# A change to a kernel

A Trainium2 kernel in raw Bass. Each change is traced through the code before it is run; then its result is given, and at the end why.

## The inputs

From the reference program:

~~~python
D_MODEL = 1024
BATCH = 1
SEQ = 512
DEPTH = 2
MEM_LEN = 256
N_EVEN = (DEPTH + 1) // 2
N_ODD = DEPTH // 2
MIX_WIDTH = D_MODEL
EPS = 1e-6
Q_BLOCK = 128
HGRN_DIM = 128
HGRN_WIDTH = MIX_WIDTH // 2
HGRN_HEADS = HGRN_WIDTH // HGRN_DIM
HGRN_CHUNK = 64
DIFF_WIDTH = MIX_WIDTH - HGRN_WIDTH
DIFF_HEADS = 4
DIFF_V_DIM = DIFF_WIDTH // DIFF_HEADS
DIFF_QK_DIM = DIFF_V_DIM // 2
FOX_WIDTH = MIX_WIDTH // 2
FOX_HEADS = 8
FOX_DIM = FOX_WIDTH // FOX_HEADS
CONV_CH = MIX_WIDTH - FOX_WIDTH
CONV_WIDTH = 31
XATTN_HEADS = 4
XATTN_DIM = D_MODEL // XATTN_HEADS
D_FF = 2816
EVEN_IN = 4 * HGRN_WIDTH + 3 * DIFF_WIDTH
EVEN_SPLITS = [HGRN_WIDTH, 2 * HGRN_WIDTH, 3 * HGRN_WIDTH, 4 * HGRN_WIDTH,
               4 * HGRN_WIDTH + DIFF_WIDTH, 4 * HGRN_WIDTH + 2 * DIFF_WIDTH]
ODD_IN = 3 * FOX_WIDTH + FOX_HEADS + 2 * CONV_CH
ODD_SPLITS = [FOX_WIDTH, 2 * FOX_WIDTH, 3 * FOX_WIDTH, 3 * FOX_WIDTH + FOX_HEADS,
              3 * FOX_WIDTH + FOX_HEADS + CONV_CH]
~~~

The reference program's inputs, by name, type and shape:

~~~text
x: float32 [1, 512, 1024]
mem: float32 [1, 256, 1024]
ffn_norm_pre: float32 [2, 2, 1024]
ffn_norm_post: float32 [2, 2, 1024]
ffn_w_gate: float32 [2, 2, 1024, 2816]
ffn_w_up: float32 [2, 2, 1024, 2816]
ffn_w_down: float32 [2, 2, 2816, 1024]
mix_norm_pre: float32 [2, 1024]
mix_norm_post: float32 [2, 1024]
even_w_in: float32 [1, 1024, 3584]
even_w_out: float32 [1, 1024, 1024]
hgrn_lb_logits: float32 [1, 512]
hgrn_norm_g: float32 [1, 512]
diff_lambda: float32 [1, 4, 64]
diff_norm_g: float32 [1, 512]
odd_w_in: float32 [1, 1024, 2568]
odd_w_out: float32 [1, 1024, 1024]
fox_f_bias: float32 [1, 8]
conv_w: float32 [1, 31, 512]
conv_b: float32 [1, 512]
conv_ln_g: float32 [1, 512]
conv_ln_b: float32 [1, 512]
xattn_norm_pre: float32 [2, 1024]
xattn_norm_post: float32 [2, 1024]
mem_norm_g: float32 [2, 1024]
xattn_w_q: float32 [2, 1024, 1024]
xattn_w_kv: float32 [2, 1024, 2048]
xattn_w_o: float32 [2, 1024, 1024]
~~~

## The kernel

This version passes the check below. Parts that the changes do not touch are left out, as marked.

~~~python
import math
from collections import Counter
import numpy as np
import concourse.bass as bass
from concourse import mybir
D = 1024
SEQ = 512
MEM = 256
FF = 2816
DEPTH = 2
assert (DEPTH + 1) // 2 == 1
P = 128
KT = D // P
# ... lines 14 to 17 left out
GC = 512
PK = 2
RAW_SLOTS = 4
SPLIT_SLOTS = 4
# ... lines 22 to 28 left out
QUADS = 3
# ... lines 30 to 33 left out
WOVEN_UNITS = ("B11", "T1", "T2", "B21", "T3", "B22", "T4")
WOVEN_SUMS = ("T1", "T2", "T3", "T4")
WOVEN_CORNERS = ("B11", "B12", "B22", "B21")
WOVEN_BY_DMA = ("B11", "B21", "B22")
# ... lines 38 to 52 left out
def stages():
    out = []
    def ffn(l, j):
        for n, (_, ng) in enumerate(FF_GROUPS):
            out.append(("gate_up", l, (j, n), ng, KT // PK))
            if n < len(FF_GROUPS) - 1:
                out.append(("quads", l, (j, n), 1, len(quad_pieces())))
            else:
                out.append(("down", l, (j, n), 2, ng))
    for l in range(DEPTH):
        ffn(l, 0)
        out.append(("even_in", l, None, 7, 4) if l % 2 == 0 else ("odd_in", l, None, 6, 4))
        late = l % 2
        out.append(("kv", l, None, KV_GROUPS - late, 2))
        out.append(("mix_out", l, "late_kv" if late else None, 2, 4))
        out.append(("xq", l, None, 2, 4))
        out.append(("xo", l, None, 2, 4))
        ffn(l, 1)
    return out
EVEN_COLS = [("a_f", 512), ("a_q", 0), ("a_g", 1536), ("a_i", 1024), ("b_q", 2048), ("b_k", 2560), ("b_v", 3072)]
ODD_COLS = [("d_g", 2056), ("c_f", 1536), ("d_a", 1544), ("c_q", 0), ("c_k", 512), ("c_v", 1024)]
TOKEN_MAJOR = ("a_i", "b_v", "c_v")
LEVELS = [64, 32, 16, 8, 4, 2, 1]
# ... lines 76 to 82 stand in the diff
    LAM_INIT = 0.8 - 0.6 * math.exp(-0.3 * 0)
    FLOAT = 4
    top = [(int(nc.sbuf_base) + 511) // 512 * 512]
    def place(name, shape, dt=f32, at=None, size=FLOAT):
        n = (int(np.prod(shape[1:])) * size + 31) // 32 * 32
        if at is None:
            at = top[0]
            top[0] += n
        assert at + n <= nc.sbuf_usable_end, (name, at + n - nc.sbuf_usable_end)
        return nc.alloc_sbuf_tensor_at(name, shape, dt, offset=at)
# ... lines 93 to 97 left out
    h = place("h", [P, TT, D])
    s_hi = place("s_hi", [P, 4, 4, HALF], f32r, h_at)
    y_at = top[0]
    y = place("y", [P, KT, SEQ])
    y_rows = place("y_rows", [P, TT, D], f32, y_at)
    corner_sums = place("corner_sums", [P, 4, 4, HALF], f32, y_at)
    x_at = top[0]
    xhi = place("xhi", [P, KT, SEQ], f32r)
    xlo = place("xlo", [P, KT, SEQ], f32r)
    raw = place("raw", [P, RAW_SLOTS, PK, GC])
    whi = place("whi", [P, SPLIT_SLOTS, PK, GC], f32r)
# ... lines 109 to 114 stand in the diff
    h_scratch = place("h_scratch", [P, D], f32, ring_at + D * FLOAT)
    rsb_at = top[0]
    rsb = place("rsb", [P, SEQ])
    c22 = place("c22", [P, 2, HALF], f32, rsb_at)
    ident = place("ident", [P, P])
# ... lines 120 to 200 left out
    pT_hi = [place(f"pT_hi{n}", [P, 2, 2 * MT, HALF], f32r, at(c)) for n, c in enumerate((NB, 10240))]
    pT_lo = [place(f"pT_lo{n}", [P, 2, 2 * MT, HALF], f32r, at(c)) for n, c in enumerate((3 * NB, 12288))]
    xv_hi = [place(f"xv_hi{n}", [P, MT, D], f32r, at(c)) for n, c in enumerate((7 * NB + 1024, 0))]
    xv_lo = [place(f"xv_lo{n}", [P, MT, D], f32r, at(c)) for n, c in enumerate((4 * NB, UN))]
    xq_hi = place("xq_hi", [P, TT, SEQ], f32r, y_at)
    xk_hi = place("xk_hi", [P, TT, MEM], f32r, y_at + NB * FLOAT)
    xq_lo = [place(f"xq_lo{n}", [P, TT, SEQ], f32r, at(c)) for n, c in enumerate((5 * NB, UN + NB))]
    xk_lo = [place(f"xk_lo{n}", [P, TT, MEM], f32r, at(c)) for n, c in enumerate((2 * NB, UN + 5 * NB + 3072))]
    PS = nc.alloc_psum_tensor("ps", [P, 8, 512], f32)
    flat = lambda t: t.rearrange("p a b -> p (a b)")
# ... lines 211 to 213 left out
    blocks_of = lambda b0, b1: PS[:, b0:b1, :].rearrange("p a (b j) -> p (a b) j", j=P)
    def sem(name):
        return nc.alloc_semaphore(name)
    x_loaded = [sem("first_half_loaded"), sem("second_half_loaded")]
    mem_loaded, rows_loaded, rest_loaded, small_loaded, stored = map(sem, (
# ... lines 219 to 225 stand in the diff
    bank_free = [sem("even_banks_free"), sem("odd_banks_free")]
    vector_step, scalar_step, pool_step = map(sem, ("vector_step", "scalar_step", "pool_step"))
    consts_ready, tables_ready, vec_ready, rest_ready, mem_squared, mem_scaled, memT_ready, lam_exp = map(sem, (
        "consts_ready", "tables_ready", "vec_ready", "rest_ready", "mem_squared", "mem_scaled", "memT_ready", "lam_exp"))
    transposed, x_transposed, post_gain_loaded, post_gain_used = map(sem, (
        "transposed", "x_transposed", "post_gain_loaded", "post_gain_used"))
    h_ready, xhi_ready, xlo_ready, m_hi_ready, m_lo_ready = map(sem, (
        "h_ready", "xhi_ready", "xlo_ready", "m_hi_ready", "m_lo_ready"))
    h_squared, ring_squared, ring_summed = map(sem, ("h_squared", "ring_squared", "ring_summed"))
    var_ready, rstd_ready, rstd_in_split, mean_ready, spread_ready, spread_used = map(sem, (
        "var_ready", "rstd_ready", "rstd_in_split", "mean_ready", "spread_ready", "spread_used"))
    pre_gain_loaded, rows_gained = sem("pre_gain_loaded"), sem("rows_gained")
    gate_scaled, up_scaled, gate_silu, product_ready, sums_ready, mid_hi_ready, mid_lo_ready = map(sem, (
        "gate_scaled", "up_scaled", "gate_silu", "product_ready", "sums_ready", "mid_hi_ready", "mid_lo_ready"))
    w11_loaded, w12_loaded, w21_loaded, combined, product_done, product_read, product_copied = map(sem, (
        "w11_loaded", "w12_loaded", "w21_loaded", "combined", "product_done", "product_read", "product_copied"))
    tile_done, y_ready, y_squared, proj_ready, v_ready, y_mixed = map(sem, (
        "tile_done", "y_ready", "y_squared", "proj_ready", "v_ready", "y_mixed"))
    scores_ready, negmax_ready, exp_done, probs_ready = map(sem, (
        "scores_ready", "negmax_ready", "exp_done", "probs_ready"))
    probsT_ready, probsT_copied, o_ready, o_copied = map(sem, (
        "probsT_ready", "probsT_copied", "o_ready", "o_copied"))
    head_scaled, kv_copied, recip_ready = sem("head_scaled"), sem("kv_copied"), sem("recip_ready")
    half_read = sem("half_read")
    squares_added = sem("squares_added")
    pT_hi_ready, pT_lo_ready, xv_hi_ready, xv_lo_ready = map(sem, (
        "pT_hi_ready", "pT_lo_ready", "xv_hi_ready", "xv_lo_ready"))
    xk_hi_ready, xk_lo_ready, xq_hi_ready, xq_lo_ready = map(sem, (
        "xk_hi_ready", "xk_lo_ready", "xq_hi_ready", "xq_lo_ready"))
    softplus_ready, level_diff, level_exp, level_ready, level_scores, level_merged = map(sem, (
        "softplus_ready", "level_diff", "level_exp", "level_ready", "level_scores", "level_merged"))
    decay_ready, cross_ready, cross_scores, cross_copied, cum_ready, cum_hi_ready, cum_lo_ready = map(sem, (
        "decay_ready", "cross_ready", "cross_scores", "cross_copied", "cum_ready", "cum_hi_ready", "cum_lo_ready"))
    sigmoid_ready, conv_ready, conv_added, conv_summed, conv_centred, conv_scaled = map(sem, (
        "sigmoid_ready", "conv_ready", "conv_added", "conv_summed", "conv_centred", "conv_scaled"))
    y_silu, cv_scaled = sem("y_silu"), sem("cv_scaled")
    input_var_ready, input_rstd_ready, rows_scaled = map(sem, ("input_var_ready", "input_rstd_ready", "rows_scaled"))
    STAGES = stages()
    R21, R22, R11, R12 = range(4)
# ... lines 265 to 270 stand in the diff
    SCALED_AT = [n + 2 for n in SPREAD_AT]
    HI_AT = [n + 1 for n in SCALED_AT[:4]]
    ADDED = 4
    TOKENS = [slice(0, HALF), slice(HALF, SEQ)]
# ... lines 275 to 286 left out
    def group_pieces(kind, g, n, arg=None, l=0):
# ... lines 288 to 290 left out
        return sum(group_pieces(kind, g, n, arg, l) for g in range(ng))
# ... lines 292 to 296 left out
    def gain_of(kind, l, arg):
        return {"even_in": MIX_PRE, "odd_in": MIX_PRE, "xq": X_PRE}[kind] + l * KT if kind != "gate_up" else \
            FFN_PRE + (2 * l + arg[0]) * KT
    def ends_sublayer(kind, arg):
        return kind in ("mix_out", "xo", "down")
    def post_gain_rows(kind, l, arg):
        if kind == "down":
            return A["ffn_norm_post"][l, arg[0]:arg[0] + 1]
        return A["mix_norm_post" if kind == "mix_out" else "xattn_norm_post"][l:l + 1]
# ... lines 306 to 309 left out
    def opens(n_stage):
        return n_stage + 1 < len(STAGES)
    def tile(t):
        return slice(t * P, (t + 1) * P)
# ... lines 314 to 349 stand in the diff
        eng.wait_ge(raw_full[n % RAW_SLOTS], 32 * (n // RAW_SLOTS + 1))
    pass_of = {base: k for k, (base, _, _) in enumerate(passes)}
    units_at = {base + i: (k, units) for k, (base, _, _) in enumerate(passes) for i, units in enumerate(quad_pieces())}
    READS = ["P1", "P2", "P5", "P6", "P3a", "P3b", "P7a", "P7b", "P4a", "P4b"]
# ... lines 354 to 357 left out
    def product_out(k, name):
        pairs = sum(opening(i) for i in range(k))
        if opening(k) and name in COPIES:
            return product_copied, len(COPIES) * pairs + 1 + COPIES.index(name)
        own = [n for n in READS if not (opening(k) and n in COPIES)]
        return product_read, len(READS) * k - len(COPIES) * pairs + 1 + own.index(name)
# ... lines 364 to 383 left out
    for kind, l, arg, ng, n in STAGES:
# ... lines 385 to 394 left out
    class Engine:
# ... lines 396 to 399 left out
        def run(self, ins, s=None, n=1):
            s = self.chain if s is None else s
            self.made[s.name] += n
            ins.then_inc(s, n)
            self.last = (s, self.made[s.name])
        def own(self):
            self.eng.wait_ge(*self.last)
        def await_(self, s, n=1):
            self.seen[s.name] += n
            self.eng.wait_ge(s, self.seen[s.name])
        def release_banks(self):
            self.eng.wait_ge(*self.last).then_inc(bank_free[self.group % 2], 1)
        def group_done(self):
            self.eng.wait_ge(pieces_used, self.piece + SPLIT_SLOTS)
# ... lines 414 to 420 left out
    def _(sp):
        def load_x(half):
            sp.dma_start(h[:, 2 * half:2 * half + 2, :],
                         A["x"][0][half * HALF:(half + 1) * HALF].rearrange("(t p) d -> p t d", p=P)).then_inc(x_loaded[half], 16)
        def load_rest():
            r = 0
            for name in ("mem_norm_g", "hgrn_norm_g", "diff_norm_g", "conv_b", "conv_ln_g", "conv_ln_b"):
                src = A[name].rearrange("l (k p) -> (l k) p", p=P)
                sp.dma_start(rows[r:r + src.shape[0], 1, :], src).then_inc(rest_loaded, 16)
                r += src.shape[0]
            sp.dma_start(rows[0:CONV_W * CONV_T, 2, :],
                         A["conv_w"][0].rearrange("w (c p) -> (w c) p", p=P)).then_inc(rest_loaded, 16)
            sp.dma_start(mem_in[:], A["mem"][0].rearrange("(t p) d -> p t d", p=P)).then_inc(mem_loaded, 16)
            sp.dma_start(lam_in[:], A["diff_lambda"].broadcast_to([P, 4, 64])).then_inc(small_loaded, 16)
            with nc.allow_non_contiguous_dma("eight biases, one to a partition"):
                sp.dma_start(fbias[:, 0:1], A["fox_f_bias"].rearrange("o h -> h o")).then_inc(small_loaded, 16)
# ... lines 437 to 444 stand in the diff
            base, _, q0 = passes[k]
            w = A["ffn_w_down"][l, j]
            if k == 0:
                sp.wait_ge(memT_ready, 1)
            else:
                await_lo(sp, passes[k - 1][0] + len(quad_pieces()) - 1)
                if q0 == 0:
                    sp.wait_ge(pieces_used, base - 4 * FF_GROUPS[0][1] + 1 + SPLIT_SLOTS)
            for n in corners:
                t, loaded, odd, c0 = ((w11, w11_loaded, 1, 0), (w12, w12_loaded, 1, GC), (w21, w21_loaded, 0, 0))[n]
                for q in range(QUADS):
                    k0 = (2 * (q0 + q) + odd) * P
                    sp.dma_start(t[:, q, :], w[k0:k0 + P, c0:c0 + GC]).then_inc(loaded, 16)
        def last_corner(w, k0, n):
            def halves(slot):
                for i in range(n):
                    yield raw[:, slot, i, :], w[k0 + 2 * i * P:k0 + (2 * i + 1) * P, GC:D]
# ... lines 462 to 477 left out
        def four_rows(w, k0, c0):
            def halves(slot):
                dst = raw[:, slot].rearrange("p a (b n) -> p (a b) n", n=256)
# ... lines 481 to 484 left out
        def forget_rows(w, c0):
            def halves(slot):
                dst = raw[:, slot].rearrange("p a (b n) -> p (a b) n", n=P)
# ... lines 488 to 490 left out
            return halves
        def keep_h():
            kept[0] += 1
            sp.wait_ge(rows_scaled, TT * kept[0])
# ... lines 495 to 505 stand in the diff
            first_piece = piece
            if kind == "gate_up":
                j, n = arg
                g0 = FF_GROUPS[n][0]
                after = piece + stage_pieces(kind, l, arg, ng, np_)
                for g in range(ng):
                    for kp in range(4):
# ... lines 513 to 516 left out
                        if loads == RAW_SLOTS:
                            load_rest()
                        if woven(kind, l, arg, g):
                            w = A["ffn_w_gate" if WOVEN_CORNERS[kp][2] == "1" else "ffn_w_up"][l, j]
# ... lines 521 to 564 left out
            if ends_sublayer(kind, arg):
                sp.wait_ge(pieces_used, first_piece + 1 + SPLIT_SLOTS)
                if ended:
                    sp.wait_ge(post_gain_used, ended)
                if kind == "down" and scaled_rows("gate_up", l, arg):
                    restore_h()
                sp.dma_start(post_gain[:], post_gain_rows(kind, l, arg).broadcast_to([P, D])).then_inc(post_gain_loaded, 16)
                ended += 1
                if opens_scaled(n_stage):
                    _, l_next, (j_next, _), _, _ = STAGES[n_stage + 1]
                    sp.dma_start(pre_gain[:], A["ffn_norm_pre"][l_next, j_next:j_next + 1].broadcast_to([P, D])).then_inc(pre_gain_loaded, 16)
        assert piece == total_pieces
        parts = [(t, 0, D) for t in range(TT - 1)] + [(TT - 1, 0, D // 2), (TT - 1, D // 2, D)]
        for n, (t, c0, c1) in enumerate(parts):
            sp.wait_ge(h_ready, TT * (ended - 1) + n + 1)
            sp.dma_start(out[0, t * P:(t + 1) * P, c0:c1], h[:, t, c0:c1]).then_inc(stored, 16)
        sp.wait_ge(stored, 16 * len(parts))
    @block.gpsimd
    def _(pool):
# ... lines 584 to 591 left out
        E.run(g.memset(neg_half[:], -0.5))
        on_diagonal(ident[:], [[-1, P]])
        E.own()
        pool.wait_ge(*E.last).then_inc(consts_ready, 1)
        def power(n, c0=0, to=rstd, of=var):
# ... lines 597 to 604 stand in the diff
        def make_tables():
            on_diagonal(head_sel_f[:], [[-1, FOX_HEADS], [0, P]])
            on_diagonal(ident_bf[:], [[-1, P]])
            E.run(g.iota(position[:], pattern=[[1, SEQ]], base=0, channel_multiplier=0,
                         allow_small_or_imprecise_dtypes=True))
# ... lines 610 to 618 left out
            for n, L in enumerate(LEVELS):
# ... lines 620 to 632 left out
        for n_stage, (kind, l, arg, ng, np_) in enumerate(STAGES):
# ... lines 634 to 673 left out
    def _(act):
        E = Engine(act, scalar_step)
        a = nc.scalar.activation
        def split(n):
            slot = n % SPLIT_SLOTS
            if raw_of[n] is None:
                split_units(n, slot)
                return
            from_slot = raw_of[n] % RAW_SLOTS
            if n in sum_at:
                act.wait_ge(corners_summed, sum_at[n][0])
# ... lines 685 to 692 stand in the diff
                return
            hi, full = piece_rows(whi, slot, len(gains)), piece_rows(raw, from_slot, len(gains))
# ... lines 695 to 700 stand in the diff
            for i, (name, q) in enumerate(units):
                if name == "B11":
                    act.wait_ge(w11_loaded, loaded_corners(k))
                elif name == "B21":
                    act.wait_ge(w21_loaded, loaded_corners(k))
                elif name == "B22":
                    at_raw = first_raw + q // 2
                    act.wait_ge(raw_full[at_raw % RAW_SLOTS], 32 * (at_raw // RAW_SLOTS + 1))
                else:
                    act.wait_ge(combined, sum_made(k, name, q))
                if i == 0:
                    act.wait_ge(pieces_used, n + 1)
                last = a(whi[:, slot, i, :], unit_source(k, name, q), ACT.Copy)
            last.then_inc(hi_made, 1)
# ... lines 715 to 734 left out
        def square_tile(kind, bank, t, done):
            if t == TT - 1:
                act.wait_ge(pieces_used, done)
# ... lines 738 to 740 left out
        def close_sublayer(kind, n, n_stage):
# ... lines 742 to 744 left out
            if kind != "down":
                act.wait_ge(pieces_used, done)
# ... lines 747 to 753 left out
            def next_h(t):
                E.await_(h_ready)
                act.wait_ge(h_squared, E.made[h_squared.name])
# ... lines 757 to 811 left out
        def input_hi(k, ready=None):
            if ready is not None:
                E.await_(ready)
            E.run(a(xhi[:, k, :], y[:, k, :], ACT.Copy), xhi_ready)
        softplus_last = [None]
        def softplus_step(n):
# ... lines 818 to 821 left out
            elif n == 1:
                E.run(a(soft[:], soft[:], ACT.Exp, scale=-1.0))
            elif n == 2:
                E.run(a(soft[:], soft[:], ACT.Ln, bias=ones[:, 0:1]), softplus_ready)
# ... lines 826 to 831 stand in the diff
        def exponents_of(nk_of, probs):
            t0 = E.seen[probsT_ready.name]
            def exponents(i):
                E.await_(negmax_ready)
                if i >= 2:
# ... lines 837 to 852 left out
        def attention(n_steps, n_blocks, o_copy, exponents, probsT, meanwhile=None, kv_layer=None, started=False,
# ... lines 854 to 856 left out
            for i in range(n_steps + 2):
# ... lines 858 to 873 left out
                if kv_layer is not None and i - 1 in kv_at and kv_at.index(i - 1) % 2 == 1:
                    n = kv_at.index(i - 1)
                    act.wait_ge(pieces_used, base + n + 1 + SPLIT_SLOTS)
# ... lines 877 to 916 left out
        def plain_high(g, mids):
            act.wait_ge(product_ready, mids)
            a(plain_hi[:, 2 * g:2 * g + 2, :], paired(mid[:, 4:8, :]), ACT.Copy).then_inc(mid_hi_ready, 2)
        def block_high(g, mids):
            act.wait_ge(product_ready, mids)
            a(mid_hi[:, g, 4:7, :], mid[:, 4:7, :], ACT.Copy).then_inc(mid_hi_ready, 1)
        def sums_of_blocks_high(g, sums):
            act.wait_ge(sums_ready, sums)
            a(mid_hi[:, g, 0:4, :], mid[:, 0:4, :], ACT.Copy).then_inc(mid_hi_ready, 1)
# ... lines 926 to 935 left out
        def weave(w, group, mids, held_mid):
# ... lines 937 to 939 left out
            def keep(unit, dst, src):
                act.wait_ge(pieces_used, base + unit + 1 + SPLIT_SLOTS)
                a(dst, src, ACT.Copy).then_inc(product_kept, 1)
# ... lines 943 to 965 left out
            act.wait_ge(pieces_used, base + len(WOVEN_UNITS) + SPLIT_SLOTS)
            a(c21, x_out, ACT.Silu).then_inc(gate_silu, 1)
        mids = sums = 0
        for n_stage, (kind, l, arg, ng, np_) in enumerate(STAGES):
# ... lines 970 to 1016 left out
            if kind == "quads":
                k = pass_of[base_piece - 2]
                def copy(name):
                    if opening(k):
                        src, dst, done = product_at(k, name, E.group)
                        if done is None:
                            act.wait_ge(pieces_used, passes[k][0] + len(quad_pieces()) + SPLIT_SLOTS)
# ... lines 1024 to 1166 left out
            if kind == "odd_in":
# ... lines 1168 to 1186 left out
                act.wait_ge(pieces_used, E.piece + 1 + SPLIT_SLOTS)
# ... lines 1188 to 1208 left out
    def _(dve):
        E = Engine(dve, vector_step)
        v = nc.vector
        def split(n):
            slot = n % SPLIT_SLOTS
            if raw_of[n] is None:
                dve.wait_ge(hi_made, n + 1)
# ... lines 1216 to 1220 left out
            from_slot = raw_of[n] % RAW_SLOTS
# ... lines 1222 to 1224 left out
            if gains is None:
                dve.wait_ge(hi_made, n + 1)
                v.tensor_tensor(flat(wlo[:, slot]), flat(raw[:, from_slot]), flat(whi[:, slot]).bitcast(f32),
                                SUB).then_inc(lo_made, 1)
                return
            dve.wait_ge(hi_made, n + 1)
            lo, hi, full = [piece_rows(t, at_slot, len(gains)) for t, at_slot in ((wlo, slot), (whi, slot), (raw, from_slot))]
            for k, c in enumerate(gains):
                last = v.scalar_tensor_tensor(out=lo[:, k, :], in0=full[:, k, :], scalar=vec[:, c:c + 1],
                                              in1=hi[:, k, :].bitcast(f32), op0=MUL, op1=SUB)
            last.then_inc(lo_made, 1)
        def sum_corners(n):
            if n not in sum_at:
                return
            count, name, unit, corner = sum_at[n]
            b11, b12, b22, b21 = [raw[:, corner[c] % RAW_SLOTS] for c in WOVEN_CORNERS]
            if name == "T1":
                await_raw(dve, corner["B11"])
                await_raw(dve, corner["B12"])
                ins = v.tensor_tensor(flat(b12), flat(b12), flat(b11), SUB)
            if name == "T2":
                await_raw(dve, corner["B22"])
                await_lo(dve, unit["T1"])
                ins = v.tensor_tensor(flat(b12), flat(b22), flat(b12), SUB)
            if name == "T3":
                await_lo(dve, unit["B11"])
# ... lines 1251 to 1260 stand in the diff
                split(E.piece + LOOKAHEAD)
                sum_corners(E.piece + LOOKAHEAD + 1)
            E.piece += 1
        def variance(src, n, cols):
            E.run(v.tensor_scalar(var[:, 0:cols], src, 1.0 / n, EPS, MUL, ADD), var_ready)
# ... lines 1266 to 1269 left out
        def input_lo(k, src=None):
            E.await_(xhi_ready)
            E.run(v.tensor_tensor(xlo[:, k, :], y[:, k, :] if src is None else src, xhi[:, k, :].bitcast(f32), SUB),
# ... lines 1273 to 1286 left out
        def memory_lo(l, ks=range(KT)):
# ... lines 1288 to 1293 left out
        def reads_of(k, group):
            def read(name):
                src, dst, done = product_at(k, name, group)
                if done is None:
                    dve.wait_ge(pieces_used, passes[k][0] + len(quad_pieces()) + SPLIT_SLOTS)
# ... lines 1299 to 1302 left out
                elif E.made[product_read.name]:
                    dve.wait_ge(product_read, E.made[product_read.name])
# ... lines 1305 to 1311 left out
        def t2_sums(k, q0, n):
            base, first_raw, _ = passes[k]
            at_raw = first_raw + q0 // 2
            await_lo(dve, base + piece_of(quad_units().index(("T1", q0 + n - 1))))
            dve.wait_ge(combined, len(SUMS) * k + 1)
            dve.wait_ge(raw_full[at_raw % RAW_SLOTS], 32 * (at_raw // RAW_SLOTS + 1))
            E.run(v.tensor_tensor(w12[:, q0:q0 + n, :], raw[:, at_raw % RAW_SLOTS, 0:n, :], w12[:, q0:q0 + n, :], SUB), combined)
        def t3_sums(k, q0, n):
            await_lo(dve, passes[k][0] + piece_of(quad_units().index(("B11", q0 + n - 1))))
            dve.wait_ge(combined, sum_made(k, "T2", q0))
            E.run(v.tensor_tensor(w11[:, q0:q0 + n, :], w12[:, q0:q0 + n, :], w11[:, q0:q0 + n, :], SUB), combined)
        def t4_sums(k, q0, n):
            await_lo(dve, passes[k][0] + piece_of(quad_units().index(("B21", q0 + n - 1))))
# ... lines 1325 to 1356 left out
        def close_sublayer(kind, n, n_stage):
# ... lines 1358 to 1377 left out
            def add_second(t):
                if kind != "down":
                    return
                if t == TT - 1:
                    dve.wait_ge(pieces_used, done + n)
# ... lines 1383 to 1386 left out
            def weigh(t):
                result_variance(t)
                made = gained(t, 1, second)
# ... lines 1390 to 1395 left out
            def update(t, made, parts=1):
                dve.wait_ge(*made)
# ... lines 1398 to 1404 left out
            def gain_rows(t):
                if t == 0:
                    E.await_(pre_gain_loaded, 16)
                dve.wait_ge(h_ready, E.made[h_ready.name])
                E.run(v.tensor_tensor(y_rows[:, t, :], h[:, t, :], pre_gain[:], MUL), rows_gained)
            if kind == "down":
                dve.wait_ge(pieces_used, done)
# ... lines 1412 to 1428 left out
            if not opens(n_stage):
                update(0, take(0))
                update(1, take(1))
                made = take(2)
# ... lines 1433 to 1440 left out
            if opens_scaled(n_stage):
# ... lines 1442 to 1451 left out
                made = take(2)
# ... lines 1453 to 1455 left out
                made = weigh(3)
# ... lines 1457 to 1468 left out
            made = take(1)
# ... lines 1470 to 1474 left out
            made = take(2)
            add_second(3)
            update(2, made)
            made = weigh(3)
# ... lines 1479 to 1525 left out
        dve.wait_ge(consts_ready, 1).then_inc(lo_made, RAW_SLOTS)
# ... lines 1527 to 1587 left out
        def plain_low(g, mids):
            dve.wait_ge(mid_hi_ready, 2 * mids)
            v.tensor_tensor(plain_lo[:, 2 * g:2 * g + 2, :], paired(mid[:, 4:8, :]),
                            plain_hi[:, 2 * g:2 * g + 2, :].bitcast(f32), SUB).then_inc(mid_lo_ready, 2)
        def block_sums(mids):
# ... lines 1593 to 1600 left out
            v.tensor_tensor(mid[:, S4, :], a12, mid[:, S2, :], SUB).then_inc(sums_ready, 1)
        def block_low(g, mids):
            dve.wait_ge(mid_hi_ready, 2 * mids - 1)
            v.tensor_tensor(mid_lo[:, g, 4:7, :], mid[:, 4:7, :], mid_hi[:, g, 4:7, :].bitcast(f32),
                            SUB).then_inc(mid_lo_ready, 1)
        def sums_of_blocks_low(g, mids):
            dve.wait_ge(mid_hi_ready, 2 * mids)
            v.tensor_tensor(mid_lo[:, g, 0:4, :], mid[:, 0:4, :], mid_hi[:, g, 0:4, :].bitcast(f32),
                            SUB).then_inc(mid_lo_ready, 1)
        def token_sums(step):
# ... lines 1611 to 1626 left out
            if step == 6:
                dve.wait_ge(s_made, E.made[s_made.name])
# ... lines 1629 to 1634 left out
        def weave(w, group, mids, held_mid):
# ... lines 1636 to 1639 left out
            def unit_done(name):
                dve.wait_ge(pieces_used, base + WOVEN_UNITS.index(name) + 1 + SPLIT_SLOTS)
# ... lines 1642 to 1658 left out
            v.tensor_tensor(c11[:], y_out, c11[:], ADD).then_inc(c11_ready, 1)
# ... lines 1660 to 1662 left out
            v.tensor_tensor(c22[:], x_out, c22[:], ADD).then_inc(c22_ready, 1)
# ... lines 1664 to 1677 left out
        for n_stage, (kind, l, arg, ng, np_) in enumerate(STAGES):
# ... lines 1679 to 1772 left out
            for g in range(straight(kind, ng)):
# ... lines 1774 to 1848 left out
                else:
# ... lines 1850 to 1853 left out
                    scale = {"c_q": 0.125}.get(name, 0.0625 if kind == "xq" else None)
# ... lines 1855 to 1995 left out
            if kind == "odd_in":
# ... lines 1997 to 2009 left out
                for c in range(1, CONV_T):
                    dve.wait_ge(ring_squared, KT + c + 1)
# ... lines 2012 to 2026 left out
            if kind == "xq":
# ... lines 2028 to 2032 left out
                def output_lo(n):
                    b, m = divmod(n, 2)
                    ks = slice(4 * (b // 2) + 2 * m, 4 * (b // 2) + 2 * m + 2)
# ... lines 2036 to 2049 left out
    def _(pe):
# ... lines 2051 to 2056 left out
        def kv_piece(l, base, i):
            g, kp = divmod(i, 2)
            weights(base + i)
            if kp == 0:
# ... lines 2061 to 2064 left out
                else:
                    E.seen[m_lo_ready.name] += KT
                    pe.wait_ge(m_lo_ready, E.seen[m_lo_ready.name])
            slot = (base + i) % SPLIT_SLOTS
            wh, wl = [t[:, slot].rearrange("p a (b n) -> p (a b) n", n=256) for t in (whi, wlo)]
# ... lines 2070 to 2079 left out
            last.then_inc(pieces_used, 1)
# ... lines 2081 to 2125 left out
        def quads(k, m0):
# ... lines 2127 to 2133 left out
            def step(unit, t, block, bank, fresh, frees=False, ends=False):
# ... lines 2135 to 2140 left out
                hi, lo = mid_hi[:, q, block, toks], mid_lo[:, q, block, toks]
                out = PS[:, bank + t, :]
                opening = mm(out, hi, wlo[:, slot, i, :], start=fresh, stop=False, skip_group_check=True)
                if held[0]:
                    opening.then_inc(pieces_used, 1)
# ... lines 2146 to 2148 left out
                if frees and unit == len(units) - 1:
                    last.then_inc(pieces_used, 1)
# ... lines 2151 to 2153 left out
                elif frees:
                    last.then_inc(pieces_used, 1)
# ... lines 2156 to 2189 left out
        def last_group(bank, n_kp, src_hi, src_lo, ready, opens, rows):
# ... lines 2191 to 2195 left out
            for kp in range(lead):
                piece(kp, range(TT)).then_inc(pieces_used, 1)
# ... lines 2198 to 2205 left out
            for kp in range(lead, lead + 2):
                piece(kp, (2, 3)).then_inc(pieces_used, 1)
# ... lines 2208 to 2217 left out
            for kp in range(lead + 2, n_kp):
                piece(kp, (3,)).then_inc(pieces_used, 1)
            E.piece += n_kp
        def first_group(ended, rows=False):
# ... lines 2222 to 2247 left out
            for kp in range(whole):
                pe.wait_ge(xlo_ready, ready + 2 * TT)
                piece(kp, TOKENS[1], stop=kp == whole - 1).then_inc(pieces_used, 4 - kp if kp == whole - 1 else 1)
# ... lines 2251 to 2299 left out
        def weights(n):
            await_lo(pe, n)
        def feature_major(slot, kp, n_kp, bank, src_hi, src_lo, k_of, n=SEQ):
# ... lines 2303 to 2309 left out
        def token_major(slot, kp, n_kp, bank, src_hi, src_lo, tiles):
            for i in range(PK):
                k = 2 * kp + i
                for t in tiles:
                    toks = slice(t * P, (t + 1) * P)
                    last = three(PS[:, bank + t, :], src_hi[:, k, toks], src_lo[:, k, toks],
                                 whi[:, slot, i, :], wlo[:, slot, i, :], kp + i == 0,
                                 kp == n_kp - 1 and i == PK - 1)
            return last
        def forget_gates(slot, bank):
            w = [t[:, slot].rearrange("p a (b n) -> p (a b) n", n=P) for t in (whi, wlo)]
            for k in range(KT):
                last = three(PS[:, bank, :], w[0][:, k, :], w[1][:, k, :], xhi[:, k, :], xlo[:, k, :],
                             k == 0, k == KT - 1)
            return last
        def weave(w, bank):
            base, x, y, z = woven_base[w], bank, bank + 1, bank + 2
            if E.made["s_used"] == 0 or w == woven_first_of(w):
                E.made["s_used"] += 1
                pe.wait_ge(s_lo_ready, 4 * E.made["s_used"])
            corner_of = {"B11": (0, 0), "B21": (4, 0), "T4": (4, 1)}
            sum_of = {"T1": 0, "T2": 1, "T3": 2, "B22": 3}
# ... lines 2332 to 2338 stand in the diff
                    hi, lo = s_hi[:, sum_of[name]], s_low(sum_of[name])
                for k in range(4):
                    for c in range(2):
                        cols = slice(c * P, (c + 1) * P)
                        last = three(PS[:, bank, c * HALF:(c + 1) * HALF], wh[:, k, cols], wl[:, k, cols],
                                     hi[:, k, :], lo[:, k, :], start and k == 0 and c == 0,
                                     stop and k == 3 and c == 1, skip_group_check=True)
                last.then_inc(pieces_used, 1)
            unit("B11", x, True, True)
            unit("T1", z, True, True)
            pe.wait_ge(product_kept, 3 * w + 1)
            unit("T2", x, False, True)
            unit("B21", y, True, True)
            pe.wait_ge(product_kept, 3 * w + 3)
            unit("T3", x, False, True)
            unit("B22", z, False, True)
# ... lines 2355 to 2357 left out
        pe.wait_ge(consts_ready, 1).then_inc(pieces_used, SPLIT_SLOTS)
# ... lines 2359 to 2378 left out
        for n_stage, (kind, l, arg, ng, np_) in enumerate(STAGES):
# ... lines 2380 to 2387 left out
            if kind == "gate_up":
                def body(base, group):
                    bank = 4 * (group % 2)
                    for kp in range(4):
# ... lines 2392 to 2394 left out
                        feature_major(slot, kp, 4, bank, xhi, xlo, lambda a_, b_: 2 * a_ + b_).then_inc(pieces_used, 1)
# ... lines 2396 to 2421 left out
            for g in range(straight(kind, ng)):
                wait_banks(E.group)
                if kind == "mix_out" and g == 1:
                    pe.wait_ge(*((head_scaled, KT) if l % 2 == 0 else (conv_scaled, CONV_T)))
# ... lines 2426 to 2446 left out
                for n_piece in range(n_kp):
# ... lines 2448 to 2459 left out
                    else:
                        pe.wait_ge(xlo_ready, x_ready + (KT if name == "c_f" else (4, 4, 8, 8)[kp] if kind == "xo" else 2 * kp + 2))
# ... lines 2462 to 2464 left out
                    last.then_inc(pieces_used, 1)
# ... lines 2466 to 2512 left out
            if kind == "even_in":
# ... lines 2514 to 2517 left out
                def b_piece(p):
# ... lines 2519 to 2525 left out
                    last.then_inc(pieces_used, 1)
# ... lines 2527 to 2586 left out
                def meanwhile(i):
# ... lines 2588 to 2590 left out
                    if i in SQUARES_AT:
                        pe.wait_ge(head_scaled, 4 + SQUARES_AT.index(i))
# ... lines 2593 to 2680 left out
def kernel(**inputs):
    import concourse.bacc as bacc
    from concourse.bass_utils import run_bass_kernel_spmd
    nc = bacc.Bacc("TRN2", target_bir_lowering=False, num_devices=1, dynamic_dma_scratch_size=2048)
    arrays, tensors = {}, {}
    for name in INPUTS:
        a = np.ascontiguousarray(inputs[name])
        arrays[name + "_dram"] = a
# ... lines 2689 to 2694 stand in the diff
~~~

## The check

Each version is built for the chip and then run in the instruction-level simulator with its race detector on. The run must end, and the outputs must be finite and agree with the reference within bounds. A version can fail by a data race, a semaphore race, a deadlock, NaN or inf, wrong values, a read of memory that it has not written, or a refusal by the build. The simulator fills memory that was never written with NaN and refuses most reads of bytes that still belong to an earlier tile.

## Change 1, to the kernel above

~~~diff
--- before.py
+++ after.py
@@ -76,7 +76,7 @@
 CROSS = [(1, 0), (2, 1), (3, 2), (2, 0), (3, 1), (3, 0)]
 CROSS_SLOT = [0, 2, 1, 3]
 O_BANK = [6, 7, 4, 5]
-def build(nc, A, out, h_kept):
+def build(nc, A, out, h_kept, mem_kept):
     f32, f32r, bf16, i8 = mybir.dt.float32, mybir.dt.float32r, mybir.dt.bfloat16, mybir.dt.int8
     ALU, ACT, AX = mybir.AluOpType, mybir.ActivationFunctionType, mybir.AxisListType
     MUL, ADD, SUB = ALU.mult, ALU.add, ALU.subtract
@@ -109,6 +109,7 @@
     wlo = place("wlo", [P, SPLIT_SLOTS, PK, GC], f32r)
     memT_at = top[0]
     memT = place("memT", [P, KT, MEM])
+    lo_aside = place("lo_aside", [P, 2, PK, GC], f32r, memT_at)
     ring_at = top[0]
     ring = place("ring", [P, 4, SEQ])
     y_scratch = place("y_scratch", [P, 2, GC], f32, ring_at)
@@ -219,7 +220,8 @@
         "mem_loaded", "rows_loaded", "rest_loaded", "small_loaded", "stored"))
     raw_full = [sem(f"raw_full{i}") for i in range(RAW_SLOTS)]
     hi_made, lo_made, pieces_used = map(sem, ("hi_made", "lo_made", "pieces_used"))
-    raw_added = [sem(f"raw_added{i}") for i in range(SPLIT_SLOTS)]
+    raw_added = [sem(f"{name.lower()}_added") for name in WOVEN_BY_DMA]
+    negated, mem_stored, mem_back = map(sem, ("negated", "mem_stored", "mem_back"))
     corners_summed, s_made, s_hi_ready, s_lo_ready = map(sem, ("corners_summed", "s_made", "s_hi_ready", "s_lo_ready"))
     h_stored, h_back = sem("h_stored"), sem("h_back")
     product_kept, c11_ready, c11_silu, c22_ready = map(sem, ("product_kept", "c11_ready", "c11_silu", "c22_ready"))
@@ -265,6 +267,7 @@
     S_HELD_IN = [R22, R11, R21, R12]
     S_MADE = [0, 2, 1, 3]
     S_HIGH_AT = [6, 7, 8, 9]
+    low_part = lambda n: lo_aside[:, lo_by_dma[n][1]] if n in lo_by_dma and lo_by_dma[n][1] < 2 else wlo[:, n % SPLIT_SLOTS]
     s_low = lambda s: s_lo_early[:, s] if s < 3 else s_lo_last[:]
     SQUARES_AT = [5, 9, 13]
     SPREAD_AT = [1, 2, 3, 4, 6, 10, 14]
@@ -314,36 +317,38 @@
     def columns(g):
         return slice(g * GC, (g + 1) * GC)
     raw_of, raw_split, passes = [], [], []
-    sum_at, corner_unit, corner_raw, lo_by_dma, woven_base, woven_group = {}, {}, {}, set(), [], {}
+    sum_at, lo_by_dma, woven_base, woven_group = {}, {}, [], {}
     for n_stage, (kind, l, arg, ng, n) in enumerate(STAGES):
         if kind != "quads":
             for g in range(ng):
                 if not woven(kind, l, arg, g):
                     for _ in range(group_pieces(kind, g, n, arg, l)):
                         raw_of.append(len(raw_split))
-                        raw_split.append((len(raw_of) - 1,))
+                        raw_split.append(("lo", len(raw_of) - 1))
                     continue
                 base, raw0 = len(raw_of), len(raw_split)
                 unit = {name: base + i for i, name in enumerate(WOVEN_UNITS)}
                 corner = {name: raw0 + i for i, name in enumerate(WOVEN_CORNERS)}
-                held_in = {"B11": "B11", "B21": "B21", "B22": "B22", "T1": "B12", "T2": "B12", "T3": "B11", "T4": "B12"}
+                held_in = {"B11": "B11", "B21": "B21", "B22": "B22", "T1": "B12", "T2": "B12", "T3": "B11", "T4": "B21"}
                 raw_of += [corner[held_in[name]] for name in WOVEN_UNITS]
-                raw_split += [(unit["T3"],), (unit["T4"],), (unit["B22"],), (unit["B21"], unit["T4"])]
                 for name in WOVEN_SUMS:
                     sum_at[unit[name]] = len(sum_at) + 1, name, unit, corner
-                lo_by_dma |= {unit[name] for name in WOVEN_BY_DMA}
+                raw_split += [("lo", unit["T3"]), ("sum", unit["T4"]), ("lo", unit["B22"]), ("lo", unit["T4"])]
+                for i, name in enumerate(WOVEN_BY_DMA):
+                    lo_by_dma[unit[name]] = len(woven_base), i
                 woven_group[n_stage, g] = len(woven_base)
                 woven_base.append(base)
             continue
         place_of = lambda name, q: len(raw_of) + piece_of(quad_units().index((name, q)))
         passes.append((len(raw_of), len(raw_split), FF_GROUPS[arg[1]][0]))
-        raw_split += [(place_of("B22", min(q + 1, QUADS - 1)),) for q in range(0, QUADS, 2)]
+        raw_split += [("lo", place_of("B22", min(q + 1, QUADS - 1))) for q in range(0, QUADS, 2)]
         raw_of += [None] * n
     def woven_first_of(w):
         return w // len(WOVEN) * len(WOVEN)
     def await_lo(eng, n):
         if n in lo_by_dma:
-            eng.wait_ge(raw_added[n % SPLIT_SLOTS], 16 * sum(m in lo_by_dma for m in range(n % SPLIT_SLOTS, n + 1, SPLIT_SLOTS)))
+            w, i = lo_by_dma[n]
+            eng.wait_ge(raw_added[i], 16 * (w + 1))
         else:
             eng.wait_ge(lo_made, RAW_SLOTS + sum(m not in lo_by_dma for m in range(n + 1)))
     def await_raw(eng, n):
@@ -437,8 +442,11 @@
         def load(n, halves):
             slot = n % RAW_SLOTS
             if n >= RAW_SLOTS:
-                for m in raw_split[n - RAW_SLOTS]:
+                made, m = raw_split[n - RAW_SLOTS]
+                if made == "lo":
                     await_lo(sp, m)
+                else:
+                    sp.wait_ge(corners_summed, sum_at[m][0])
             for dst, src in halves(slot):
                 sp.dma_start(dst, src).then_inc(raw_full[slot], 16)
         def load_corners(k, l, j, corners=range(3)):
@@ -495,11 +503,17 @@
             for half in range(2):
                 sp.dma_start(h_kept[half * HALF:(half + 1) * HALF].rearrange("(t p) d -> p t d", p=P),
                              h[:, 2 * half:2 * half + 2, :]).then_inc(h_stored, 16)
+            if kept[0] == 1:
+                sp.wait_ge(m_lo_ready, KT)
+                sp.dma_start(mem_kept.rearrange("(k p) n -> p k n", p=P), memT[:]).then_inc(mem_stored, 16)
         def restore_h():
             sp.wait_ge(h_stored, 32 * kept[0])
             for half in range(2):
                 sp.dma_start(h[:, 2 * half:2 * half + 2, :],
                              h_kept[half * HALF:(half + 1) * HALF].rearrange("(t p) d -> p t d", p=P)).then_inc(h_back, 16)
+            if l == 1 and arg[0] == 0:
+                sp.wait_ge(mem_stored, 16)
+                sp.dma_start(memT[:], mem_kept.rearrange("(k p) n -> p k n", p=P)).then_inc(mem_back, 16)
         kept = [0]
         piece = ended = loads = 0
         for n_stage, (kind, l, arg, ng, np_) in enumerate(STAGES):
@@ -597,8 +611,9 @@
             E.await_(var_ready)
             E.run(g.tensor_tensor(to[:, c0:c0 + n], of[:, c0:c0 + n], neg_half[:, 0:n], ALU.pow), rstd_ready)
         def add_raw(n):
-            pool.wait_ge(hi_made, n + 1)
-            g.dma_start(wlo[:, n % SPLIT_SLOTS], raw[:, raw_of[n] % RAW_SLOTS], accum_op=ADD).then_inc(raw_added[n % SPLIT_SLOTS], 16)
+            w, i = lo_by_dma[n]
+            pool.wait_ge(negated, len(WOVEN_BY_DMA) * w + i + 1)
+            g.dma_start(low_part(n), raw[:, raw_of[n] % RAW_SLOTS], accum_op=ADD).then_inc(raw_added[i], 16)
         def input_power(t):
             E.await_(input_var_ready)
             E.run(g.tensor_tensor(rstd_in[:, t:t + 1], var_in[:, t:t + 1], neg_half[:, 0:1], ALU.pow), input_rstd_ready)
@@ -685,8 +700,9 @@
             else:
                 await_raw(act, raw_of[n])
             act.wait_ge(pieces_used, n + 1)
-            if n in lo_by_dma:
-                a(flat(wlo[:, slot]), flat(raw[:, from_slot]), ACT.Copy, scale=-1.0)
+            for m in (n, n + 1):
+                if m in lo_by_dma and (m == n) == (lo_by_dma[m][1] != 1):
+                    negate(m)
             gains = piece_gain[n]
             if gains is None:
                 a(flat(whi[:, slot]), flat(raw[:, from_slot]), ACT.Copy).then_inc(hi_made, 1)
@@ -695,6 +711,14 @@
             for k, c in enumerate(gains):
                 last = a(hi[:, k, :], full[:, k, :], ACT.Copy, scale=vec[:, c:c + 1])
             last.then_inc(hi_made, 1)
+        def negate(n):
+            w, i = lo_by_dma[n]
+            await_raw(act, raw_of[n])
+            if i < 2 and w:
+                act.wait_ge(pieces_used, woven_base[w - 1] + WOVEN_UNITS.index(WOVEN_BY_DMA[i]) + 1 + SPLIT_SLOTS)
+            if (w, i) == (0, 0):
+                act.wait_ge(mem_stored, 16)
+            a(flat(low_part(n)), flat(raw[:, raw_of[n] % RAW_SLOTS]), ACT.Copy, scale=-1.0).then_inc(negated, 1)
         def split_units(n, slot):
             k, units = units_at[n]
             _, first_raw, _ = passes[k]
@@ -826,6 +850,8 @@
             if n < 3:
                 softplus_last[0] = E.last
         def memory_input(l, ks=range(KT)):
+            if l == 1 and 0 in ks:
+                act.wait_ge(mem_back, 16)
             for k in ks:
                 E.run(a(m_hi[l % 2][:, k, :], memT[:, k, :], ACT.Copy,
                         scale=vec[:, MEM_G + l * KT + k:MEM_G + l * KT + k + 1]), m_hi_ready)
@@ -1251,10 +1277,10 @@
                 dve.wait_ge(corners_summed, count - 1)
                 ins = v.tensor_tensor(flat(b11), flat(b12), flat(b11), SUB)
             if name == "T4":
-                await_raw(dve, corner["B21"])
+                await_lo(dve, unit["B21"])
                 await_lo(dve, unit["T2"])
                 dve.wait_ge(corners_summed, count - 1)
-                ins = v.tensor_tensor(flat(b12), flat(b21), flat(b12), SUB)
+                ins = v.tensor_tensor(flat(b21), flat(b21), flat(b12), SUB)
             ins.then_inc(corners_summed, 1)
         def split_next():
             if E.piece + LOOKAHEAD < total_pieces:
@@ -2332,7 +2358,7 @@
             def unit(name, bank, start, stop):
                 n = base + WOVEN_UNITS.index(name)
                 weights(n)
-                wh, wl = [t[:, n % SPLIT_SLOTS].rearrange("p a (b n) -> p (a b) n", n=256) for t in (whi, wlo)]
+                wh, wl = [t.rearrange("p a (b n) -> p (a b) n", n=256) for t in (whi[:, n % SPLIT_SLOTS], low_part(n))]
                 if name in corner_of:
                     hi, lo = [token_half(t, *corner_of[name]) for t in (xhi, xlo)]
                 else:
@@ -2689,6 +2715,7 @@
         tensors[name] = nc.dram_tensor(name + "_dram", a.shape, mybir.dt.from_np(a.dtype), kind="ExternalInput").ap()
     out = nc.dram_tensor("out_dram", (1, SEQ, D), mybir.dt.float32, kind="ExternalOutput").ap()
     h_kept = nc.dram_tensor("h_kept", (SEQ, D), mybir.dt.float32).ap()
-    build(nc, tensors, out, h_kept)
+    mem_kept = nc.dram_tensor("mem_kept", (D, MEM), mybir.dt.float32).ap()
+    build(nc, tensors, out, h_kept, mem_kept)
     r = run_bass_kernel_spmd(nc, [arrays], core_ids=[0])
     return r.results[0]["out_dram"]
~~~

### Trace

1. Hunks in order.
   - `build` gains `mem_kept`, a DRAM tensor.
   - `lo_aside` is placed at `memT_at`.
   - `raw_added` becomes three semaphores, one per DMA-made corner. `negated`, `mem_stored` and `mem_back` are added.
   - `low_part` sends B11 and B21 lows to `lo_aside`, all others to `wlo`.
   - T4 is now held in the B21 raw slot. `raw_split` holds one tagged condition per raw slot, and `lo_by_dma` becomes a dict.
   - `load` waits for either a low part or a corner sum.
   - `keep_h` stores memT and `restore_h` reloads it.
   - `add_raw` waits for `negated` instead of `hi_made`.
   - ACT `split` calls `negate`, which for B21 runs one piece early. `memory_input` waits for `mem_back`.
   - The T4 sum writes `b21`. PE `unit` reads `low_part(n)`.

2. Does the alias fit? memT is 8 x 256 x 4 = 8192 bytes per partition. `lo_aside` is 2 x 2 x 512 x 4 = 8192 bytes. They cover the same bytes exactly and nothing grows. The DRAM side is (1024, 256), viewed as `(k p) n -> p k n`, giving [128, 8, 256], which matches `memT[:]`.

3. Is memT saved before it is overwritten? SP waits `m_lo_ready, KT`, so the layer 0 memory lows are made. It then stores with +16. ACT's first negate, (w, i) = (0, 0), waits `mem_stored, 16`. Index (0, 1) comes later on ACT. The first `keep_h` call site is left out. `pre_gain` is loaded only when a sublayer ends, so a scaled gate_up cannot be the first stage. On the printed lines the save is ordered.

4. Is the restore ordered? In the down stage SP waits `pieces_used, first_piece + 1 + SPLIT_SLOTS`, so every earlier woven unit has been read by PE. The first down stage with l = 1 and j = 0 reloads memT, and ACT waits `mem_back, 16` before its layer 1 reads. For (1, 1), negate comes after ACT waits on pieces beyond kv, and PE used those only after `m_lo_ready`. The position of the layer 1 `memory_input` calls is left out.

5. Counts of `negated`. In a weave with base b, B11 is b, T1 b+1, T2 b+2, B21 b+3, T3 b+4, B22 b+5 and T4 b+6. `split(b)` negates i = 0. `split(b+2)` finds m = n+1 with i = 1 and negates B21. `split(b+5)` negates i = 2. The order is 0, 1, 2, which matches `3*w + i + 1`. `raw_added[i]` climbs by 16 per weave and is waited at 16*(w+1). One add per semaphore per weave keeps these counts simple. Before reuse of an aside slot, negate waits for the previous weave's unit through `pieces_used`.

6. T4 in place: does the sum overwrite B21 before its high part has been copied? The sum of b+6 is issued after DVE `split(b+5)`, hence after `split(b+4)`. That one is T3, which is not DMA-made, and it waits `hi_made, b+5`. This count includes B21's high copy. The DMA read of `b21` is closed by `await_lo(dve, unit["B21"])`. For T3 overwriting `b11`, `split(b+1)` waits `hi_made, b+2`, so that high copy is finished too.

7. B12's slot is now released at the T4 sum. Its readers are the T1 and T2 high and low copies and the T3 and T4 sums. T4 waits `await_lo(unit["T2"])`, and T2's low part follows its high part. The reload of raw0+5 is ordered after all of them.

8. Now B22's slot: `raw_split` gives `("lo", unit["B22"])`, so load raw0+6 waits only `raw_added[2] >= 16*(w+1)`. Who must have read raw0+2 by then? The readers are the T2 sum, negate, the accumulating DMA and ACT's high copy `a(flat(whi[:, slot]), flat(raw[:, from_slot]), ACT.Copy)`. In `split(b+5)` ACT issues negate, which increments `negated`, and then the high copy, which increments `hi_made`. Pool waits only `negated` and starts the DMA, whose completion raises `raw_added[2]`. No edge on that path includes the high copy.

9. Does another wait of SP close step 8? Load raw0+4 waits T3's low, which implies `hi_made >= b+5` and leaves out b+5's own copy. Load raw0+5 waits the T4 sum, issued before DVE `split(b+6)`, the first printed wait for `hi_made, b+7`. Its waits are B21's low, T2's low and earlier sums. DVE lines inside `split` for a DMA-made unit are left out. Only raw0+7 waits T4's low, and it comes after raw0+6. On the printed lines the SP write of raw0+6 and ACT's read of raw0+2 are unordered. Earlier, raw0+5 waited T4's low part and `add_raw` waited `hi_made, n + 1`, each of which covered the high copy.

10. The same lost wait touches PE. `weights(n)` is `await_lo(pe, n)`, and `unit` then reads `whi[:, n % SPLIT_SLOTS]`. For B11, `raw_added[0]` follows negate, not the copy into whi. For B21 it is weaker: its negate runs in `split(b+2)`, before the high copies of both T2 and B21. T2's `lo_made` gives `hi_made >= b+3`, whereas B21's copy makes b+4. ACT could be held in `split(b+3)` while the DMA has landed.

11. Could `product_kept` close step 10? PE waits 3w+1 before T2 and 3w+3 before T3, and these are later ACT instructions. If ACT's lookahead placed `split(b+3)` before the first keep, B21 would be ordered. The lookahead and the interleaving are left out. For B11, no wait after `weights(base)` and before the first matmul is printed apart from `s_lo_ready` in the first weave, a DVE increment. This read of whi therefore has no printed edge from ACT's write.

12. Can timing hide it? The high copy covers 1024 elements per partition. By the Trainium skill's page on ScalarE this is about 1 us, while its DMA page gives a fixed cost of about 2 us. The copy will usually finish first, so values are probably right. Finishing first is not an ordering, and the race detector is on.

13. Deadlock check: early negation of B21 needs raw0+3, whose load waits the condition of raw0-1, a previous group's low part. That does not depend on this weave, so no cycle forms on the printed lines. Negating into `lo_aside` and accumulating from GpSimd keep legal memories, and accumulate on that queue is the allowed one.

14. Weighing: the memT alias, the counts and the in-place T4 close. Dropping the `hi_made` wait from `add_raw` leaves PE's read of whi for B11, and SP's reload of B22's raw slot, without an edge from ACT's high copy. The first is met at the first woven B11, unless an unseen wait covers it. The reload follows in the same weave. The forecast is a data race, with values likely right by timing and some doubt from the omitted lines.

Verdict before the run: it fails with a data race (chance of passing: 24 in 100).

### Result

The version failed with a data race.

~~~text
RaceCondition: Single-core race (core 0)
READ(whi_59) without proper synchronization with prior op WRITE(whi_59) which is Activation instruction #618, but this READ is only synchronized with Activation instructions through #617.
Prior Instruction I-3140 : ACT Activation out=[dt.float32r@whi_59_set+2048:[[4096, 128], [1, 1024]]] in=[dt.float32@raw_58_set+2048:[[4096, 128], [1, 1024]], 0, 1, 0] func=ActivationFunctionType.Copy  update:S[hi_made]++1
Current Instruction I-15178 :  PE Matmult wait:S[b11_added]>=16 out=[dt.float32@ps_set:[[4096, 128], [1, 256]]] in=[dt.float32r@xlo_57_set:[[4096, 128], [1, 256]], dt.float32r@whi_59_set+2048:[[4096, 128], [1, 128]]] start_tensor_calc=True stop_tensor_calc=False tile_size=(128, 128) tile_position=(0, 0) 
~~~

## Trying a fix

Step 10 found this fault. The Activation write #618 is the first woven B11 high copy into whi, with `update:S[hi_made]++1`; PE waits only `b11_added>=16`, reaching #617, the negate. The shared `await_lo` must also require `hi_made`, which covers step 9's B22 reload.

~~~diff
--- before.py
+++ after.py
@@ -349,4 +349,5 @@
         if n in lo_by_dma:
             w, i = lo_by_dma[n]
+            eng.wait_ge(hi_made, n + 1)
             eng.wait_ge(raw_added[i], 16 * (w + 1))
         else:
~~~

For B11, B21 and B22, PE and SP now wait for both the accumulated low part and ACT's high copy, while Pool can still start its DMA from `negated`. ACT increments `hi_made` in piece order, so `n + 1` is the right count. The extra wait needs no later raw load, so a deadlock is unlikely, and no space changes. The main doubt is a second race in the memT alias or the left-out lines that this message hid. Chance of passing: 80 in 100.

The patched version passed the check.

With the added wait the whole kernel, left-out lines included, passes the check; the patched version was not run on a chip. The patch cures the fault and keeps the early DMA start. Restoring `hi_made` in `add_raw` would also mend it, but give that start up. The forecast's "PE and SP now wait for both" is too wide for SP: of the three corners, `raw_split` gives SP only `("lo", unit["B22"])`. The SP half was not tested alone.

## Why change 1 failed

Of an engine's compute work, a wait on a DMA's completion covers only what the DMA's start was ordered after. Engines synchronize only through semaphores, as the Trainium skill's architecture overview states. Before the change, `add_raw` waited `hi_made, n + 1`, so the completion implied the high copy. The missing edge is real on a chip. B11's high copy directly follows its negate and would usually finish within the DMA's fixed cost, so harm there is possible but not certain.

The trace in hindsight. The forecast of a data race was right. Step 10 decided it, and step 11 was right that no printed wait closes the B11 case.

One detail of step 11 is wrong: the `s_lo_ready` wait is printed before `unit("B11", x, True, True)`, so before `weights(base)` and not after it. It is also made whenever `w == woven_first_of(w)`, not only in the first weave. Its conclusion stands, since no wait is printed between `weights(n)` and the first matmul.

Step 7's list of B12's readers is short: the T1 and T2 sums read `b12` too. Both come before the T4 sum on DVE, and T4 waits the sums before it, so its conclusion stands.

Step 12's timing counts a single high copy. That fits B11 and B22, but B21's negate is followed by the high copies of both T2 and B21, and ACT can wait in between, so it says less there.

Steps 8 and 9, on SP's reload of B22's raw slot, rested partly on left-out DVE lines. The message does not name that pair, so it stays likely. In the patched version the pair is ordered, because `await_lo(sp, m)` now waits `hi_made, n + 1` too. The B21 case of step 10 is covered by the same wait.

Steps 3 and 4 also leaned on left-out placement. The patched version kept the memT alias, and its check raised nothing there.

To carry over. When the wait before a DMA's start is changed or dropped, list everything that waiters on the DMA's completion also took from the old wait, such as a sibling buffer written by the engine that signalled it, and check that each still has an edge.
